# Hybrid block: two FFNs around pooling and state-space mixing

A Trainium2 kernel in Tile, and a series of changes to it. Each change is traced through the code, then its result is given.

The kernel keeps activations feature-major in two token halves of 512 and 576 columns and runs an FFN, a mixing stage with pooling and a state-space scan, and a second FFN. TensorE multiplies float32r high and low parts in three passes into PSUM; the FFN output product in `second` is built from seven block products, taken in the order of `ORDER2`, whose results `add` accumulates into the SBUF tiles `C[m, h]`. Side work such as operand fetches, sums, normalisation and spills runs as Python generators, which `tick()` steps when the estimated TensorE time `pe[0]` reaches their due time, so it is interleaved while the code is traced. SBUF tiles share a fixed number of slots per tag, and intermediates go through DRAM tiles such as `xq`, `xspill` and `convd`. The framework derives semaphore waits from the traced order of accesses.

## The inputs

The reference program's inputs, by name, type and shape:

~~~text
x_prompt: float32 [1, 1024, 1024]
x_sample: float32 [8, 8, 1024]
state_pool: float32 [1, 8, 15, 1024]
state_conv: float32 [1, 8, 3, 3072]
state_ssm: float32 [1, 8, 32, 64, 128]
norm_ffn1: float32 [1, 1024]
ffn1_w_in: float32 [1, 1024, 5632]
ffn1_w_out: float32 [1, 2816, 1024]
norm_mix: float32 [1, 1024]
w_in: float32 [1, 1024, 8224]
pool_w_group: float32 [1, 4, 256, 256]
pool_scale: float32 [1, 1024]
pool_w_out: float32 [1, 1024, 1024]
conv_w: float32 [1, 4, 3072]
conv_b: float32 [1, 3072]
dt_bias: float32 [1, 32]
a_log: float32 [1, 32]
d_skip: float32 [1, 32]
ssd_norm: float32 [1, 2048]
ssd_w_out: float32 [1, 2048, 1024]
w_o: float32 [1, 1024, 1024]
norm_ffn2: float32 [1, 1024]
ffn2_w_in: float32 [1, 1024, 5632]
ffn2_w_out: float32 [1, 2816, 1024]
norm_final: float32 [1024]
~~~

## The kernel

This version passes the check below. Parts that the changes do not touch are left out, as marked.

~~~python
from contextlib import ExitStack
import concourse.bass as bass
import concourse.tile as tile
from concourse import mybir
from concourse.masks import make_identity
from concourse._compat import with_exitstack
F32 = mybir.dt.float32
F32R = mybir.dt.float32r
I32 = mybir.dt.int32
AF = mybir.ActivationFunctionType
ALU = mybir.AluOpType
P = 128
D = 1024
KD = D // P
FF = 2816
NFF = FF // P
SEQ = 1024
NB, NT = 8, 8
NS = NB * NT
EPS = 1e-6
HIST = 15
CH = 128
NH, NG, HPG, HD, DS = 32, 4, 8, 64, 128
CONVD = 3072
OFF_U, OFF_Z, OFF_X, OFF_B, OFF_C = 0, 1024, 3072, 5120, 5632
OFF_DT, OFF_G0, OFF_G1 = 6144, 6176, 7200
HALVES = (0, 1)
NTOK = (512, 576)
PIECES = (((0, 512),), ((0, 288), (288, 576)), ((0, 256),), ((256, 576),))
HALF_OF = (0, 1, 1, 1)
NPAIR = (256, 288)
N_ACT, N_PAIR, N_BIG, N_PD = 42, 8, 3, 4
N_RAW, N_W = 6, 3
N_FX, N_S, N_PDF = 17, 4, 6
N_PLAIN, N_APART = (3, 2), 1
N_GATE = (6, 4)
PRODUCTS = (("1", 0), ("2", 1), ("6", 0), ("5", 2), ("7", 0), ("3", 2), ("4", 0))
N_FP = 4
STEP = (5.0, 3.8)
STEP_S = 1.0
POST, RIPE = 1.0, 3.0
GP = (1.5, 1.2)
HN_AT, HN_PACE = 3.0, 3.2
MP = 2.0
R_WAIT0 = 3.5
R_WAIT = 0.5
F_Y = 0.5
X1_AT = 4.0
T_AT, T_PACE = 2.0, 1.5
TURN_AT, CONST_AT = 60.0, 40.0
HP, HP_ST, HP_EV, HP_SC = 40, 0, 60, 80
SETS = (((0,), (1,), (2,), (3,)), ((0, 1), (2,), (3,)))
PART_AT, PART_W, PART_PACE = 20.0, 4.0, 3.0
NKK, NQ, NA = NFF // 2, 272, 32
ORDER2 = "4251736"
BLOCKS2 = {"1": ((0, 0), (1, 1)), "2": ((0, 1), (1, 1)), "3": ((0, 0),), "4": ((1, 1),), "5": ((0, 0), (1, 0)),
           "6": ((0, 1), (0, 0)), "7": ((1, 0), (1, 1))}
MINUS2 = "67"
INTO2 = {"1": ((0, 0, 1), (1, 1, 1)), "2": ((1, 0, 1), (1, 1, -1)), "3": ((0, 1, 1), (1, 1, 1)),
         "4": ((0, 0, 1), (1, 0, 1)), "5": ((0, 0, -1), (0, 1, 1)), "6": ((1, 1, 1),), "7": ((0, 0, 1),)}
IN_PAIRS = "457"
LO_POOL = "36"
X_AT, X_PACE = 5.0, 2.2
SUM_PACE = 1.5
@with_exitstack
def tile_hybrid_pool_ssd_macaron(
    ctx: ExitStack,
# ... lines 68 to 74 left out
):
    nc = tc.nc
    V, S, T, G = nc.vector, nc.scalar, nc.tensor, nc.gpsimd
    dma = nc.sync.dma_start
    cp = ctx.enter_context(tc.tile_pool(name="const", bufs=1))
    sp = ctx.enter_context(tc.tile_pool(name="work", bufs=2))
    dp = ctx.enter_context(tc.tile_pool(name="dram", bufs=1, space=bass.MemoryType.DRAM))
    uid = [0]
    def nm(s):
        uid[0] += 1
        return f"{s}_{uid[0]}"
    def act(shape=(P, 576), dt=F32, name="a"):
        return sp.tile(list(shape), dt, tag="act", bufs=N_ACT, name=nm(name))
    def pair(n, name="hl"):
        t = sp.tile([P, 2, 576], F32R, tag="pair", bufs=N_PAIR, name=nm(name))
        return t[:, 0, :n], t[:, 1, :n], t
    stage = {}
    def open_stage(name, npd):
        st = ExitStack()
        stage["p"] = st.enter_context(tc.tile_pool(name=name, bufs=2))
        stage["ps"] = st.enter_context(tc.tile_pool(name=name + "_psum", bufs=8, space=bass.MemoryType.PSUM))
        stage["npd"], stage["name"] = npd, name
        return st
    def big(dt=F32, name="b"):
        return stage["p"].tile([P, 4, 576], dt, tag="big", bufs=N_BIG, name=nm(name))
    def small(shape, name="s", bufs=2, dt=F32, pool=None):
        return (pool or stage["p"]).tile(list(shape), dt, tag=name, bufs=bufs, name=nm(name))
    def fx(dt=F32, name="x"):
        if stage["name"] == "mix":
            return act((P, 576), dt, name)
        return stage["p"].tile([P, 592], dt, tag="fx", bufs=N_FX, name=nm(name))
    def psum(tag="ps", name="ps"):
        npd = stage["npd"]
        return stage["ps"].tile([P, 512], F32, tag=tag, bufs=npd if tag == "pd" else 8 - npd, name=nm(name))
# ... lines 109 to 111 left out
        def __init__(self, gen, delay):
            self.gen, self.due, self.done = gen, pe[0] + delay, False
        def step(self):
            try:
                self.due = pe[0] + (next(self.gen) or 0.0)
            except StopIteration:
                self.done = True
                chains.remove(self)
    def start(gen, delay=0.0):
        c = Chain(gen, delay)
        chains.append(c)
        return c
    def later(delay, fn):
        def g():
            fn()
            return
            yield
        return start(g(), delay)
    def hold_back(d):
        for c in chains:
            c.due += d
    def finish(c):
        while not c.done:
            c.step()
    def tick():
        while chains:
            c = min(chains, key=lambda q: q.due)
            if c.due > pe[0]:
                return
            c.step()
    def mm(out, lhsT, rhs, start=True, stop=True, free=False):
        T.matmul(out, lhsT, rhs, start=start, stop=stop, skip_group_check=free)
        pe[0] += max(out.free_size(), 64) / 2400.0 * (1 if rhs.dtype == F32R else 4)
    def tr(out, in_, idn):
        T.transpose(out, in_, idn)
        pe[0] += 0.107
    def const(shape, src, name):
        t = cp.tile(list(shape), F32, tag=name, name=name)
        nc.scalar.dma_start(t, src)
        return t
    ident = cp.tile([P, P], F32, tag="ident", name="ident")
    make_identity(nc, ident)
    ones = cp.tile([P, P], F32, tag="ones", name="ones")
    G.memset(ones, 1.0)
    mhalf = cp.tile([P, 8], F32, tag="mhalf", name="mhalf")
    G.memset(mhalf, -0.5)
    rows = []
    def row_vec(src1d, n):
        rows.append((src1d, n))
        return sum(r[1] for r in rows[:-1])
# ... lines 162 to 172 left out
    cols = cp.tile([P, nr], F32, tag="cols", name="cols")
# ... lines 174 to 184 left out
    tri = cp.tile([P, P], F32, tag="tri", name="tri")
    strict = cp.tile([P, P], F32, tag="strict", name="strict")
    tri_s = cp.tile([NS, NS], F32, tag="tri_s", name="tri_s")
    strict_s = cp.tile([NS, NS], F32, tag="strict_s", name="strict_s")
    bsel = cp.tile([NS, NB], F32, tag="bsel", name="bsel")
    bsel3 = cp.tile([96, 4], F32, tag="bsel3", name="bsel3")
    invcnt = cp.tile([P, 16], F32, tag="invcnt", name="invcnt")
    dtb = cp.tile([NH, 1], F32, tag="dtb", name="dtb")
    Abc = cp.tile([P, NH], F32, tag="Abc", name="Abc")
    Dcol = cp.tile([P, 16], F32, tag="Dcol", name="Dcol")
# ... lines 195 to 214 left out
    xspill = [[dp.tile([P, NTOK[h]], F32, tag=f"xs{h}_{m}", name=f"xspill{h}_{m}") for m in range(KD)] for h in HALVES]
    accd = [[dp.tile([P, NTOK[h]], F32, tag=f"ac{h}_{m}", name=f"accd{h}_{m}") for m in range(KD)] for h in HALVES]
    acs_d = [dp.tile([4, NH, CH], F32, tag=f"acsd{h}", name=f"acsd{h}") for h in HALVES]
    acs_sd = dp.tile([NH, NS], F32, tag="acssd", name="acssd")
    cd_sd = dp.tile([NH, NB], F32, tag="cdsd", name="cdsd")
    dtd_sd = dp.tile([NS, NH], F32, tag="dtdsd", name="dtdsd")
    def spill(name, n):
        return [[dp.tile([P, NTOK[h]], F32, tag=f"{name}{h}_{k}", name=f"{name}{h}_{k}") for k in range(n)] for h in HALVES]
    convd, zd, gd, dhd, dld = (spill(*a) for a in (("cv", 24), ("zd", 16), ("gd", 16), ("dh", KD), ("dl", KD)))
    xnd = [dp.tile([P, NTOK[0]], F32, tag=f"xn{k}", name=f"xnd{k}") for k in range(KD)]
    dtp = [dp.tile([P, 576], F32, tag=f"dtp{h}", name=f"dtp{h}") for h in HALVES]
    ahead = {}
    def hold(t, src):
        G.tensor_copy(t[:1, :1], src)
    def load_w(w, k0, nk, c0, ncol=P, behind=None, keep=False):
        if (k0, c0) in ahead:
            return ahead.pop((k0, c0))
        if (w.tensor.name, k0, c0) in parted:
            nth[0] += 1
            out = []
            for t, src in zip(("wh", "wl"), parted[w.tensor.name, k0, c0]):
                if nth[0] % 2:
                    o = sp.tile([P, 4 * P], F32, tag="wraw", bufs=N_RAW, name=nm(t)).bitcast(F32R)
                else:
                    o = sp.tile([P, 4 * P], F32R, tag=t, bufs=N_W, name=nm(t))
# ... lines 240 to 243 left out
        raw, wh, wl = (sp.tile([P, 4 * P], d, tag=t, bufs=n, name=nm(t))[:, : nk * ncol]
                       for t, d, n in (("wraw", F32, N_RAW), ("wh", F32R, N_W), ("wl", F32R, N_W)))
        if behind is not None:
            hold(raw, behind)
        dma(raw.rearrange("p (k c) -> p k c", c=ncol),
            w[k0 * P : (k0 + nk) * P, c0 : c0 + ncol].rearrange("(k p) c -> p k c", p=P))
        with tc.high_priority(hp[0]):
            S.activation(wh, raw, AF.Copy)
            V.tensor_tensor(wl, raw, wh.bitcast(F32), op=ALU.subtract)
        if keep:
            to = [dp.tile([P, nk * P], F32, tag=nm("part"), name=nm("part")) for _ in range(2)]
            for a, b in zip(to, (wh, wl)):
                dma(a, b.bitcast(F32))
            parted[w.tensor.name, k0, c0] = to
        return wh.rearrange("p (k c) -> p k c", c=ncol), wl.rearrange("p (k c) -> p k c", c=ncol)
    parted, nth = {}, [0]
    def part(w, chunks, wait=PART_W, pace=PART_PACE):
        for k0, nk, c0 in chunks:
# ... lines 262 to 265 left out
            a = fx(F32R, "ph")[:, : nk * P]
            split(t, a, t.bitcast(F32R))
            to = [dp.tile([P, nk * P], F32, tag=nm("part"), name=nm("part")) for _ in range(2)]
            dma(to[0], a.bitcast(F32))
            dma(to[1], t)
            parted[w.tensor.name, k0, c0] = to
            yield pace
    def products(out, Wh, Wl, kk, cs, xs, k, nk):
        for ps_, (W, lo_) in enumerate(((Wh, False), (Wh, True), (Wl, False))):
            for (h, fh, fl), pts in zip(xs, out):
                X = (fl if lo_ else fh)[k]
                for pt, (a, b) in zip(pts, PIECES[h]):
                    mm(pt[:, : b - a], W[:, kk, cs], X[:, a:b],
                       start=(k == 0 and ps_ == 0), stop=(k == nk - 1 and ps_ == 2))
    def banks(xs, tag, name):
        return [[psum(tag, name) for _ in PIECES[x[0]]] for x in xs]
    def dense(w, rk0, nk, c0, xs, tag="pd", name="pd", keep=False):
        out = banks(xs, tag, name)
        for kb in range(0, nk, 4):
            n4 = min(4, nk - kb)
            wh, wl = load_w(w, rk0 + kb, n4, c0, keep=keep and xs[0][0] == 0)
            for kk in range(n4):
                products(out, wh, wl, kk, slice(0, P), xs, kb + kk, nk)
                tick()
        return out
    def dense2(w, rk0, c0, xs, tags=("pd", "pd"), name="pd"):
        wh, wl = load_w(w, rk0, 2, c0, 2 * P)
        for j in range(2):
            out = banks(xs, tags[j], name)
            for k in range(2):
                products(out, wh, wl, k, slice(j * P, (j + 1) * P), xs, k, 2)
            yield out
            tick()
    def split(src, hi, lo, scale=1.0):
        S.activation(hi, src, AF.Identity, scale=scale)
        if isinstance(scale, float) and scale == 1.0:
            V.tensor_tensor(lo, src, hi.bitcast(F32), op=ALU.subtract)
        else:
            V.scalar_tensor_tensor(lo, src, scale, hi.bitcast(F32), op0=ALU.mult, op1=ALU.subtract)
    def rsqrt(r, ss):
        G.tensor_tensor(r, ss, mhalf[: ss.shape[0], : ss.shape[1]], op=ALU.pow)
    def along(out, r, i, n=P):
        tr(out, r[:n, i : i + 1].broadcast_to([n, P]), ident[:n, :n])
    def rstd(tiles, h, count, out, pace=1.0):
        N = NTOK[h]
# ... lines 311 to 346 left out
    def scaled(out, pts, h, r):
        for pt, (a, b) in zip(pts, PIECES[h]):
            V.tensor_tensor(out[:, a:b], pt[:, : b - a], r[:, a:b], op=ALU.mult)
    def func(out, pts, h, f, scale=1.0):
        for pt, (a, b) in zip(pts, PIECES[h]):
            S.activation(out[:, a:b], pt[:, : b - a], f, scale=scale)
    def wino_weights(w, ka, kb, nk, ca, cb, raws=None):
# ... lines 354 to 356 left out
        def add(a, b, op, name):
            t = stage["p"].tile([P, 4 * P], F32, tag="wsum", bufs=N_S, name=nm(name))[:, : nk * P]
            with tc.high_priority(hp[0]):
                G.tensor_tensor(t, a, b, op=op)
            return t
        def parts(a):
            wh, wl = (sp.tile([P, 4 * P], F32R, tag=t, bufs=N_W, name=nm(t))[:, : nk * P] for t in ("wh", "wl"))
            with tc.high_priority(hp[0]):
                S.activation(wh, a, AF.Copy)
                V.tensor_tensor(wl, a, wh.bitcast(F32), op=ALU.subtract)
            return wh.rearrange("p (k c) -> p k c", c=P), wl.rearrange("p (k c) -> p k c", c=P)
# ... lines 368 to 378 left out
    def wino_raw(w, ka, kb, nk, ca, cb):
        out = []
        for k0, c0 in ((ka, ca), (kb, ca), (ka, cb), (kb, cb)):
            raw = sp.tile([P, 4 * P], F32, tag="wraw", bufs=N_RAW, name=nm("wraw"))[:, : nk * P]
            dma(raw.rearrange("p (k c) -> p k c", c=P), w[k0 * P : (k0 + nk) * P, c0 : c0 + P].rearrange("(k p) c -> p k c", p=P))
            out.append(raw)
        return out
    def wino(weights, nk, xs, after, beside=True):
        banks = [[None] * 3 for _ in xs]
        for (p, b), (wh, wl) in zip(PRODUCTS, weights):
            for i, (h, X) in enumerate(xs):
# ... lines 390 to 408 left out
                tick()
    def combine(h, xn, hi, lo, hl, X, pace):
        n = NPAIR[h]
        f, s_ = slice(0, n), slice(n, 2 * n)
# ... lines 413 to 416 left out
        def sub(out, a, b):
            G.tensor_tensor(out, a, b, op=ALU.subtract)
# ... lines 419 to 445 left out
    def ffn_in(wi, ff, xs):
        out = {}
        def after0(p, i, bk):
            A, B, C = bk
# ... lines 450 to 456 left out
            def halves(o, x):
                G.tensor_tensor(o, x[:, f], x[:, s_], op=ALU.add)
# ... lines 459 to 482 left out
        def after(p, i, bk):
            h = xs[i][0]
            if h == 0:
                return after0(p, i, bk)
            n = NPAIR[h]
            A, B, C = (b[:, :n] if b is not None else None for b in bk)
            if p == "1":
                t = fx(name="t")
                out[i] = o = {"g": fx(name="g"), "t1": t[:, :n], "t5": t[:, :n], "t2": t[:, n : 2 * n]}
                S.copy(o["t1"], A)
                return
            o = out[i]
            g1, g2 = o["g"][:, :n], o["g"][:, n : 2 * n]
            if p == "2":
                V.tensor_tensor(g1, B, o["t1"], op=ALU.add)
                S.activation(g1, g1, AF.Silu)
            elif p == "6":
                S.copy(o["t2"], A)
            elif p == "5":
                S.copy(o["t5"], C)
            elif p == "7":
                V.tensor_tensor(o["t5"], A, o["t5"], op=ALU.add)
            elif p == "3":
                V.tensor_tensor(g2, C, o["t2"], op=ALU.add)
                S.activation(g2, g2, AF.Silu)
            else:
                V.tensor_tensor(g1, g1, A, op=ALU.mult)
                G.tensor_tensor(g2, g2, o["t5"], op=ALU.mult)
                produced(ff, h, o["g"])
        wino(wino_weights(wi, 0, 4, 4, ff * P, FF + ff * P), 4, xs, after)
    def ffn_in_plain(wi, ff, x):
# ... lines 514 to 516 left out
        for kb in (0, 4):
            ws = [load_w(wi, kb, 4, c0 + ff * P) for c0 in (0, FF)]
            for kk in range(4):
                for pts, (wh, wl) in zip((pg, pu), ws):
                    products([pts], wh, wl, kk, slice(0, P), [x], kb + kk, KD)
                    tick()
        func(g, pg, h, AF.Silu)
# ... lines 524 to 528 left out
    def produced(ff, h, g, spilled=False):
        made[ff, h] = None if spilled else g
        kk, odd = divmod(ff, 2)
        if odd:
            if h == 1:
                dma(xq["5"][kk], g[:, NA : NA + 2 * NQ])
        elif h == 0:
            dma(xq["2"][kk][:, :512], g[:, :512])
        else:
            dma(xq["2"][kk][:, 512 : 512 + NA], g[:, :NA])
        if odd and all((2 * kk + i, q) in made for i in range(2) for q in HALVES):
            summing.append(start(sums(kk), SUM_PACE))
    def sums(kk):
        t = {}
        for i in range(2):
            for h in HALVES:
                g = made.pop((2 * kk + i, h))
                if g is None:
                    g = fx(name="gr")
                    dma(g[:, : NTOK[h]], hdram[h][2 * kk + i])
                    yield 2.0
                t[i, h] = g
        late_ = []
        e0, e1, o0, o1 = t[0, 0], t[0, 1], t[1, 0], t[1, 1]
        a, s, b0, b1, n = slice(0, 512), slice(512, 512 + NA), slice(NA, NA + 512), slice(NA + 512, 2 * NA + 512), 2 * NQ
        def both(p, out, x0, x1, y, op):
            G.tensor_tensor(out[:, a], x0[:, a], y[:, b0], op=op)
            G.tensor_tensor(out[:, s], x1[:, :NA], y[:, b1], op=op)
            late_.append((xq[p][kk], out[:, :n]))
        def keep():
            while len(late_) > 1:
                dma(*late_.pop(0))
        both("7", fx(name="s7"), o0, o1, o1, ALU.add)
        yield SUM_PACE
        G.tensor_tensor(o0[:, a], o0[:, a], e0[:, a], op=ALU.subtract)
        G.tensor_tensor(o0[:, s], o1[:, :NA], e1[:, :NA], op=ALU.subtract)
        late_.append((xq["4"][kk], o0[:, :n]))
        yield SUM_PACE
        keep()
        both("6", fx(name="s6"), e0, e1, e1, ALU.add)
        yield SUM_PACE
        keep()
        both("1", fx(name="s1"), e0, e1, o1, ALU.add)
        yield SUM_PACE
        keep()
        G.tensor_tensor(e1[:, NA : NA + n], e1[:, NA : NA + n], o1[:, NA : NA + n], op=ALU.subtract)
        late_.append((xq["3"][kk], e1[:, NA : NA + n]))
        yield SUM_PACE
        keep()
        yield SUM_PACE
        dma(*late_.pop(0))
    def operands(prep, plain):
        X, behind = [{}, {}], []
        for h in HALVES:
            finish(prep[h][0])
            x = prep[h][1][0]
            gen = combine(h, x[3], x[1], x[2], x[4], X[h], T_PACE)
            def first(gen):
                for p in gen:
                    if p is None:
                        return
                    yield p
            c = start(first(gen), T_AT)
            plain(x[:3])
            behind.append(start(rest(c, gen)))
        for c in behind:
            finish(c)
        return X
    def ffn(wi, wo, prep, after, half=None, side=None):
        def plain(x):
            for ff in range(N_PLAIN[x[0]]):
                ffn_in_plain(wi, ff, x)
        X = operands(prep, plain)
        if side:
            side = start(side, PART_AT)
        for ff in range(N_PLAIN[1], N_PLAIN[0]):
            ffn_in(wi, ff, [(1, X[1])])
# ... lines 606 to 610 left out
        if side:
            finish(side)
        second(wo, after, half)
    def second_weights(wo, p, kp, n2, m0):
        raws = []
        for x, y in BLOCKS2[p]:
            raw = sp.tile([P, 4 * P], F32, tag="wraw", bufs=N_RAW, name=nm("wraw"))[:, : n2 * 2 * P]
            c0 = (4 * y + m0) * P
            dma(raw.rearrange("p (k c) -> p k c", c=2 * P),
                wo.rearrange("(k t p) c -> p t k c", t=2, p=P)[:, x, kp : kp + n2, c0 : c0 + 2 * P])
            raws.append(raw)
        with tc.high_priority(hp[0]):
            if len(raws) > 1:
                s = stage["p"].tile([P, 4 * P], F32, tag="wsum", bufs=N_S, name=nm("ws"))[:, : n2 * 2 * P]
                G.tensor_tensor(s, raws[0], raws[1], op=ALU.subtract if p in MINUS2 else ALU.add)
            else:
                s = raws[0]
            wh, wl = (sp.tile([P, 4 * P], F32R, tag=t, bufs=N_W, name=nm(t))[:, : n2 * 2 * P] for t in ("wh", "wl"))
            S.activation(wh, s, AF.Copy)
            V.tensor_tensor(wl, s, wh.bitcast(F32), op=ALU.subtract)
        return [t.rearrange("p (k c) -> p k c", c=2 * P) for t in (wh, wl)]
    def second(wo, after, half):
        X, C = {p: [] for p in ORDER2}, {}
        n = 2 * NQ
        def fetch_x(p, kks, pace):
            for kk in kks:
                if p in IN_PAIRS and kk < N_PAIR:
                    a, t, _ = pair(576, "hp")
                    t = t.bitcast(F32)
                else:
                    t, a = act((P, 576), F32, "hr"), act((P, 576), F32R, "hh")
                dma(t[:, :n], xq[p][kk])
                S.activation(a[:, :n], t[:, :n], AF.Identity)
                (G if p in LO_POOL else V).tensor_tensor(t[:, :n].bitcast(F32R), t[:, :n], a[:, :n].bitcast(F32), op=ALU.subtract)
                X[p].append((a, t.bitcast(F32R)))
                yield pace
        def residual(ms):
            for m in ms:
                for h in HALVES:
                    C[m, h] = fx(name="x")
                    dma(C[m, h][:, : NTOK[h]], xspill[h][m])
                yield 1.0
        def add(pt, m, side, c, sign):
            if side:
                to = [(1, NA + NQ * c, 0, NQ)]
            else:
                to = [(0, 0, 0, NQ)] if c == 0 else [(0, NQ, 0, NQ - NA), (1, 0, NQ - NA, NA)]
            for h, at, of, w in to:
                o = C[m, h][:, at : at + w]
                V.scalar_tensor_tensor(o, pt[:, of : of + w], 0.5 * sign, o, op0=ALU.mult, op1=ALU.add)
        finish(start(fetch_x(ORDER2[0], range(NKK - 1), 0.0)))
        ahead = None
        for at, p in enumerate(ORDER2):
            if ahead:
                finish(ahead)
            if at + 1 < len(ORDER2):
                last = at + 2 == len(ORDER2)
                ahead = start(fetch_x(ORDER2[at + 1], range(NKK), 1.6 if last else X_PACE), 14.0 if last else X_AT if at else 8.0)
            for m0 in (0, 2):
                pts = [[psum("pd", "po") for _ in range(2)] for _ in range(2)]
                for kp in range(0, NKK, 2):
                    n2 = min(2, NKK - kp)
                    W2 = second_weights(wo, p, kp, n2, m0)
                    for j in range(2):
                        for k in range(n2):
                            xh, xl = X[p][kp + k]
                            for i, (w, x) in enumerate(((0, xh), (0, xl), (1, xh))):
                                for c in range(2):
                                    mm(pts[j][c][:, :NQ], W2[w][:, k, j * P : (j + 1) * P], x[:, c * NQ : (c + 1) * NQ],
                                       start=kp + k == 0 and i == 0, stop=kp + k == NKK - 1 and i == 2)
                            tick()
                    if at == 0 and kp == 2:
                        while summing:
                            finish(summing.pop())
                        if m0 == 0:
                            finish(start(fetch_x(p, range(NKK - 1, NKK), 0.0)))
                        res = start(residual((0, 4, 1, 5) if m0 == 0 else (2, 6, 3, 7)))
                if at == 0:
                    finish(res)
                with tc.high_priority(HP_EV):
                    for j in range(2):
                        for c in range(2):
                            for y, side, sign in INTO2[p]:
                                add(pts[j][c], 4 * y + m0 + j, side, c, sign)
            if p == "7":
                after(0, [C[m, 0] for m in range(KD)])
            if p == "3" and half:
                half(1, [C[m, 1] for m in range(KD)])
        after(1, [C[m, 1] for m in range(KD)])
    def rest(c, gen):
        finish(c)
        yield from gen
    xq = {p: [dp.tile([P, 2 * NQ], F32, tag=f"xq{p}_{k}", name=f"xq{p}_{k}") for k in range(NKK)] for p in ORDER2}
    hdram = [[dp.tile([P, NTOK[h]], F32, tag=f"hd{h}_{k}", name=f"hd{h}_{k}") for k in range(NFF)] for h in HALVES]
    def blocks_of(h):
        bl = [(x_prompt[0, (4 * h + i) * P : (4 * h + i + 1) * P, :], i * P, P) for i in range(4)]
        if h == 1:
            bl.append((x_sample.rearrange("b t d -> (b t) d"), 512, NS))
        return bl
    def load_x(h, out):
        N = NTOK[h]
        blocks = blocks_of(h)
        nb = len(blocks)
        ss = small((P, 4, 5), "xss", 2)
        if h == 1:
            G.memset(ss, 1.0)
        raws = []
        for src, _, c in blocks:
            raws.append([])
            for q in range(2):
                t = act((P, 512), name="xin")
                if h == 1:
                    hold(t, late[0][:1, 0, :1])
                dma(t[:c, :], src[:, q * 512 : (q + 1) * 512])
                raws[-1].append(t)
        late.append(ss)
        yield X1_AT if h else 0.2
# ... lines 728 to 741 left out
        if h == 1:
            pq = psum("ps", "pxs")
            for k in range(KD):
                mm(pq[:, k * NS : (k + 1) * NS], raws[4][k // 4][:NS, (k % 4) * P : (k % 4 + 1) * P], dg[4][:NS, :NS])
        hi, lo, xn, hl = [None] * KD, [None] * KD, [None] * KD, [None] * KD
        for k in range(KD):
            pt = psum("ps", "ptx")
            for i in range(4):
                mm(pt[:, i * P : (i + 1) * P], raws[i][k // 4][:, (k % 4) * P : (k % 4 + 1) * P], dg[i])
            x = fx(name="xn") if k >= 4 else act((P, 576), name="xn")
            a, b, both = (act((P, 576), F32R, "hi"), act((P, 576), F32R, "lo"), None) if h else pair(576)
            g = cols[:, i_g1 + k : i_g1 + k + 1]
            S.activation(x[:, :512], pt, AF.Copy, scale=g)
# ... lines 755 to 759 left out
            (G if k % 2 else V).tensor_tensor(b[:, :N], x[:, :N], a[:, :N].bitcast(F32), op=ALU.subtract)
            hi[k], lo[k], xn[k], hl[k] = a, b, x, both
            yield 0.9
        out.append((h, hi, lo, xn, hl))
    def turn_x(h):
        for q in range(2):
            x = [fx(name="xr") for _ in range(4)]
            for src, c0, c in blocks_of(h):
                t = fx(name="xin2")
                dma(t[:c, :512], src[:, q * 512 : (q + 1) * 512])
                yield 7.0
                pt = psum("ps", "ptr")
                for k in range(4):
                    tr(pt[:, k * P : k * P + c], t[:c, k * P : (k + 1) * P], ident[:c, :c])
                for k in range(4):
                    (V.tensor_copy if k % 2 else S.copy)(x[k][:, c0 : c0 + c], pt[:, k * P : k * P + c])
                yield 2.0
            for k in range(4):
                dma(xspill[h][q * 4 + k], x[k][:, : NTOK[h]])
    def norm_parts(xt, h, gi, out, pace=1.0, away=None):
        N = NTOK[h]
        rr = []
        yield from rstd([t[:, :N] for t in xt], h, D, rr, pace)
        hi, lo, xn, hl = [], [], [], []
        for k in range(KD):
            x = fx(name="xn") if k >= 4 and not away else act((P, 576), name="xn")
            a, b, both = (act((P, 576), F32R, "hi"), act((P, 576), F32R, "lo"), None) if h else pair(576)
            V.scalar_tensor_tensor(x[:, :N], xt[k][:, :N], cols[:, gi + k : gi + k + 1], rr[0], op0=ALU.mult, op1=ALU.mult)
            split(x[:, :N], a[:, :N], b[:, :N])
            hi.append(a)
            lo.append(b)
            xn.append(x)
            hl.append(both)
            yield pace
            if away:
                dma(away[k], x[:, :N])
        out.append((h, hi, lo, xn, hl))
    wi1 = ffn1_w_in[0]
    prep1m = [None, None]
    def after1(h, xt):
        o = []
        if h == 0:
            prep1m[0] = start(norm_parts(xt, 0, i_gm, o, HN_PACE, xnd), HN_AT), o
        def away():
            for m in range(KD):
                dma(xspill[h][m], xt[m][:, : NTOK[h]])
                yield 2.0
        start(away(), 5.0)
        if h == 1:
            finish(prep1m[0][0])
            _, hi, lo, _, hl = prep1m[0][1][0]
            xn = [fx(name="xn") if k >= 4 else act((P, 576), name="xn") for k in range(KD)]
            for k in (0, 4, 1, 5, 2, 6, 3, 7):
                dma(xn[k][:, : NTOK[0]], xnd[k])
            prep1m[0][1][0] = (0, hi, lo, xn, hl)
            prep1m[1] = start(norm_parts(xt, 1, i_gm, o, 1.2), 0.5), o
    def mix_dt(h, xs):
        N = NTOK[h]
# ... lines 818 to 887 left out
    uhist = cp.tile([P, KD, HIST], F32, tag="uhist", name="uhist")
    chist = cp.tile([P, 24, 3], F32, tag="chist", name="chist")
    W = w_in[0]
    BASE = {"c": OFF_X, "u": OFF_U, "z": OFF_Z, "g": OFF_G0}
    BEFORE = {"c": 3, "u": HIST, "z": 0, "g": 0}
    work, hists, poster, hurry = [], {}, [None], [False]
    def post(gen):
        work.append((pe[0] + RIPE, gen))
    def post_gate(h, i, x):
        S.activation(x, x, AF.Tanh, scale=0.5)
        dma(gd[h][i], x)
        yield POST
    def post_z(h, i, x):
        S.activation(x, x, AF.Silu)
        dma(zd[h][i], x)
        yield POST
    def post_conv(h, ct, raw, new):
        N = NTOK[h]
# ... lines 906 to 926 left out
    def post_u(h, k, raw, smp):
        N = NTOK[h]
# ... lines 929 to 972 left out
    def done(kind, i, h, raw):
        H, N = BEFORE[kind], NTOK[h]
# ... lines 975 to 999 left out
    def ct0(i):
        return 16 + i % 4 if i >= 16 else i // 2
# ... lines 1002 to 1025 left out
    def proj_pair(kind, ia, ib, xs):
# ... lines 1027 to 1044 left out
        def after(p, i, bk):
            h = xs[i][0]
            n = NPAIR[h]
            f, s_ = slice(0, n), slice(n, 2 * n)
            if p == "1":
                new = act if len(xs) == 1 else fx
                out[i] = {"a": new(name="ra"), "b": new(name="rb")}
            o = out[i]
            a, b = o["a"], o["b"]
            af, as_, bf, bs = a[:, H : H + n], a[:, H + n : H + 2 * n], b[:, H : H + n], b[:, H + n : H + 2 * n]
            A, B, C = bk
            with tc.high_priority(HP):
                leave(p, h, n, o, af, as_, bf, bs, A, B, C)
            if p == "3":
                done(kind, ia, h, a)
            elif p == "4":
                done(kind, ib, h, b)
        def leave(p, h, n, o, af, as_, bf, bs, *bk):
            A, B, C = (x[:, :n] if x is not None else None for x in bk)
# ... lines 1064 to 1078 left out
    def in_proj(prep):
# ... lines 1080 to 1088 left out
        X = operands(prep, plain)
        both = [(h, X[h]) for h in HALVES]
        last = [False]
        def worker():
            while work or not last[0]:
                if work and (last[0] or hurry[0] or work[0][0] <= pe[0]):
                    yield from work.pop(0)[1]
                else:
                    yield 1.0
# ... lines 1098 to 1116 left out
    def load_d(h, k):
        out = []
        for src in (dhd, dld):
            t = act((P, NTOK[h]), F32R, "d")
            dma(t.bitcast(F32), src[h][k])
            out.append(t)
        return out
# ... lines 1124 to 1132 left out
    def turn():
        for h in HALVES:
            yield from turn_x(h)
# ... lines 1136 to 1139 left out
    def side():
        yield from part(ffn2_w_in[0], [(kb, 4, c0 + ff * P) for ff in range(N_PLAIN[0]) for kb in (0, 4) for c0 in (0, FF)])
        yield from part(w_o[0], [(kb, 4, m * P) for m in range(KD) for kb in (0, 4)])
# ... lines 1143 to 1148 left out
    def reload(h):
        t = []
        for m in range(KD):
            x_ = act((P, NTOK[h]), name="xr")
            dma(x_, xspill[h][m])
            t.append(x_)
        return t
    def pool_branch():
        f = [([None] * KD, [None] * KD) for h in HALVES]
        d = ahead_d
        def fetch_d(gi):
            for h in HALVES:
                for k in (2 * gi, 2 * gi + 1):
                    if k not in d[h]:
                        d[h][k] = load_d(h, k)
# ... lines 1164 to 1183 left out
        for m in range(KD):
# ... lines 1185 to 1195 left out
            for h in HALVES:
# ... lines 1197 to 1199 left out
                dma(accd[h][m], ts[h])
    def spread(Bf, xs4):
        out = []
        for i in range(2):
# ... lines 1204 to 1226 left out
    def ssd_a(h, g, c, Bf, Cf, xs4, dts, h0s):
        dt, acs, dtd, cd, cdp = dts
        smp = c == 4
        L = NS if smp else CH
# ... lines 1231 to 1289 left out
    UNITS = [(pr, bh) for bh in range(2) for pr in range(4)]
    def load_state(g, u):
        gp = g * 4 + u[0]
        t = act((P, 4, P), name="h0")
        dma(t, state_ssm[0, u[1] * 4 : u[1] * 4 + 4, 2 * gp : 2 * gp + 2].rearrange("b h p n -> (h p) b n"))
        return t
    def ssd_b(h, g, c, a, hold, Cf, y4, dts, h0s):
        dt, acs, dtd, cd, cdp = dts
        abs_, xp, xd, ea, btok, L, tok = a
# ... lines 1299 to 1305 left out
            def turn(h0):
                pt = psum("ps", "ph0T")
                for b in range(4):
                    tr(pt[:, b * P : (b + 1) * P], h0[:, b, :], ident)
                hT = act((P, 4, P), name="h0T")
                S.copy(hT.rearrange("p b n -> p (b n)"), pt)
                return hT
# ... lines 1313 to 1343 left out
        elif not first:
            po = psum("ps", "pyo")
            for pr in range(4):
                mm(po[:, pr * L : (pr + 1) * L], hold[:, pr * P : (pr + 1) * P], Cf[:, tok])
        py = psum("ps", "pyd")
        for i in range(HPG):
# ... lines 1350 to 1355 left out
        else:
# ... lines 1357 to 1359 left out
            G.tensor_tensor(ysl, ysl, ea, op=ALU.add)
    def ssd_st(h, g, c, a, dts):
        cd = dts[3]
        btok, xd = a[4], a[2]
        hc = c * NH + g * HPG
        hold = hstate[g]
        if c == 4:
            return None
        pst = psum("ps", "pst")
        mm(pst, btok, xd)
        hn_ = act((P, 512), name="hst")
        with tc.high_priority(HP_ST):
            if hold is None:
                S.copy(hn_, pst)
            else:
                G.tensor_tensor(hn_.rearrange("p (h d) -> p h d", d=HD), hold.rearrange("p (h d) -> p h d", d=HD),
                                cd[:, hc : hc + HPG].unsqueeze(2).broadcast_to([P, HPG, HD]), op=ALU.mult)
                V.tensor_tensor(hn_, hn_, pst, op=ALU.add)
        hstate[g] = hn_
        return hold
    def ssd_group(h, g, Bf, Cf, xs4, dts, zs):
        y4 = xs4
        prev, h0s = None, {}
        step = STEP[h]
        for c in range(4 + h):
            ga = ssd_a(h, g, c, Bf, Cf, xs4, dts, h0s)
            next(ga)
            if c == 3:
                for j in range(4):
                    z = act((P, NTOK[h]), name="z")
                    dma(z, zd[h][g * 4 + j])
                    zs.append(z)
            yield step
            if prev:
                prev += (ssd_st(h, g, *prev, dts),)
            a = yield from ga
            yield step
            if prev:
                yield from ssd_b(h, g, *prev, Cf, y4, dts, h0s)
            prev = (c, a)
        yield step
        yield from ssd_b(h, g, *prev, ssd_st(h, g, *prev, dts), Cf, y4, dts, h0s)
        if h == 1:
            pt = psum("ps", "pfin")
            for j in range(4):
                tr(pt[:, j * P : (j + 1) * P], hstate[g][:, j * P : (j + 1) * P], ident)
            fo = act((P, 512), name="fin")
            S.copy(fo, pt)
            dma(new_ssm_p[0, 0, g * HPG : (g + 1) * HPG].rearrange("(q h) p n -> (h p) q n", h=2),
                fo.rearrange("p (q n) -> p q n", n=P))
    def gating(h, g, y4, zs, out):
        N = NTOK[h]
        for j in range(4):
            (G if j % 2 and (h, g) != (1, NG - 1) else V).tensor_tensor(y4[:, j, :N], y4[:, j, :N], zs[j], op=ALU.mult)
            yield GP[0]
        rr = []
        yield from rstd([y4[:, j, :N] for j in range(4)], h, 512, rr, GP[0])
        while h * NG + g - 2 >= freed[0]:
            yield 1.0
        yh, yl = [], []
        for j in range(4):
            a, b, _ = pair(N, "yhl")
            V.tensor_tensor(y4[:, j, :N], y4[:, j, :N], rr[0], op=ALU.mult)
            split(y4[:, j, :N], a, b, cols[:, i_sn + g * 4 + j : i_sn + g * 4 + j + 1])
            yh.append(a)
            yl.append(b)
            yield GP[1]
        out.append((h, yh, yl))
        yield 7
    freed = [0]
    def fetch(h, g):
        N = NTOK[h]
        Bf, Cf = (small((P, 576), "bc", 4)[:, :N] for _ in range(2))
        xs4 = big(name="xs4")
        dma(Bf, convd[h][16 + g])
        dma(Cf, convd[h][20 + g])
        for j in range(4):
            dma(xs4[:, j, :N], convd[h][4 * g + j])
        return Bf, Cf, xs4
    def fetch_dts(h):
        t = small((P, 576), "dts", 2)
        dma(t, dtp[h])
        n = (4 + h) * NH
        cdp = dtd3 = None
        if h == 1:
            dtd3 = small((96, 2, NH), "dtd3", 1)
            for i in range(3):
                dma(dtd3[i * 32 : (i + 1) * 32], dtd_sd.rearrange("(b t) h -> t b h", b=2))
            cdp = small((P, 16, NB), "cdp", 1)
            csrc = cd_sd.rearrange("(q h) b -> h q b", h=2)
            for hh in range(2):
                dma(cdp[hh * HD : (hh + 1) * HD], csrc[hh].partition_broadcast(HD))
        return [t[:, :n], t[:, 160 : 160 + n], t[:, 320:448], t[:, 448:576], (cdp, dtd3)]
    gated = {}
    def scan():
        todo = [(h, g) for h in HALVES for g in range(NG)]
        dts = [fetch_dts(0)]
        cur = fetch(*todo[0])
        for i, (h, g) in enumerate(todo):
            if (h, g) == (0, 1):
                dts.append(fetch_dts(1))
            nxt = fetch(*todo[i + 1]) if i + 1 < len(todo) else None
            yn, zs = [], []
            yield from ssd_group(h, g, *cur, dts[h], zs)
            gated[h, g] = start(gating(h, g, cur[2], zs, yn), GP[1]), yn
            cur = nxt
    cs = start(scan())
    cs.step()
    def scanned(h, g):
        while (h, g) not in gated:
            cs.step()
        finish(gated[h, g][0])
        return gated[h, g][1][0]
    def ynorm(h, gs):
        ys = [scanned(h, g) for g in gs]
        return h, sum((y[1] for y in ys), []), sum((y[2] for y in ys), [])
    def ssd_out(h, gs, acc):
        yn = ynorm(h, gs)
        for m in range(KD):
            pb = dense(ssd_w_out[0], gs[0] * 4, 4 * len(gs), m * P, [yn], name="pso")[0]
            if gs[0] == 0:
                acc[m] = act((P, NTOK[h]), name="acc2")
            with tc.high_priority(HP_EV):
                for pt, (a, b) in zip(pb, PIECES[h]):
                    if gs[0] == 0:
                        S.copy(acc[m][:, a:b], pt[:, : b - a])
                    else:
                        V.tensor_tensor(acc[m][:, a:b], acc[m][:, a:b], pt[:, : b - a], op=ALU.add)
        freed[0] += len(gs)
    def merge(h, gs, acc):
        N = NTOK[h]
# ... lines 1491 to 1518 left out
    def out_proj(h, mh, ml):
        N = NTOK[h]
# ... lines 1521 to 1608 left out
    xf = []
    def half2(g, xt):
        finish(fin[-1])
        xf.append(xt)
        fin.append(start(final_head(g)))
    def after2(g, xt):
        if g == 0:
            def whole():
                xf.append(xt)
                yield from final_head(0)
                yield from final(0)
            fin.append(start(whole(), 2.0))
            return
        finish(fin[-1])
        fin.append(start(final(g)))
# ... lines 1624 to 1627 left out
_INS = ['x_prompt', 'x_sample', 'state_pool', 'state_conv', 'state_ssm', 'norm_ffn1', 'ffn1_w_in',
# ... lines 1629 to 1631 left out
_OUTS = [((1, 1024, 1024), 'float32'), ((8, 8, 1024), 'float32'), ((1, 1, 15, 1024), 'float32'),
# ... lines 1633 to 1646 left out
def kernel(**inputs):
# ... lines 1648 to 1655 left out
    for name, a in named:
        arrays[f"in_{name}_dram"] = a
        args.append(nc.dram_tensor(f"in_{name}_dram", a.shape, _mybir.dt.from_np(a.dtype), kind="ExternalInput").ap())
    for i, (shape, dtype) in enumerate(_OUTS):
        dt = _mybir.dt.from_np(_np.dtype(dtype))
        args.append(nc.dram_tensor(f"out_{i}_dram", shape, dt, kind="ExternalOutput").ap())
# ... lines 1662 to 1666 left out
~~~

## The check

Each version is built for the chip and then run in the instruction-level simulator with its race detector on. The run must end, and the outputs must be finite and agree with the reference within bounds. A version can fail by a data race (a PSUM bank conflict among them), a semaphore race, a deadlock, NaN or inf, wrong values, a read of memory that it has not written, or a refusal by the build. The simulator fills memory that was never written with NaN and refuses most reads of bytes that still belong to an earlier tile. Tile gives a tile its slot at its first write; tiles of one tag take their slots in the order in which the code first writes them, while other ready work may be reordered; a deadlock over slots is found when the kernel is built.

## Change 1, to the kernel above

~~~diff
--- before.py
+++ after.py
@@ -40,7 +40,7 @@
 STEP_S = 1.0
 POST, RIPE = 1.0, 3.0
 GP = (1.5, 1.2)
-HN_AT, HN_PACE = 3.0, 3.2
+HN_AT, HN_PACE = 3.0, 2.0
 MP = 2.0
 R_WAIT0 = 3.5
 R_WAIT = 0.5
@@ -52,13 +52,13 @@
 SETS = (((0,), (1,), (2,), (3,)), ((0, 1), (2,), (3,)))
 PART_AT, PART_W, PART_PACE = 20.0, 4.0, 3.0
 NKK, NQ, NA = NFF // 2, 272, 32
-ORDER2 = "4251736"
+ORDER2 = "2517436"
 BLOCKS2 = {"1": ((0, 0), (1, 1)), "2": ((0, 1), (1, 1)), "3": ((0, 0),), "4": ((1, 1),), "5": ((0, 0), (1, 0)),
            "6": ((0, 1), (0, 0)), "7": ((1, 0), (1, 1))}
 MINUS2 = "67"
 INTO2 = {"1": ((0, 0, 1), (1, 1, 1)), "2": ((1, 0, 1), (1, 1, -1)), "3": ((0, 1, 1), (1, 1, 1)),
          "4": ((0, 0, 1), (1, 0, 1)), "5": ((0, 0, -1), (0, 1, 1)), "6": ((1, 1, 1),), "7": ((0, 0, 1),)}
-IN_PAIRS = "457"
+IN_PAIRS = "214"
 LO_POOL = "36"
 X_AT, X_PACE = 5.0, 2.2
 SUM_PACE = 1.5
@@ -548,35 +548,24 @@
                     dma(g[:, : NTOK[h]], hdram[h][2 * kk + i])
                     yield 2.0
                 t[i, h] = g
-        late_ = []
         e0, e1, o0, o1 = t[0, 0], t[0, 1], t[1, 0], t[1, 1]
         a, s, b0, b1, n = slice(0, 512), slice(512, 512 + NA), slice(NA, NA + 512), slice(NA + 512, 2 * NA + 512), 2 * NQ
         def both(p, out, x0, x1, y, op):
             G.tensor_tensor(out[:, a], x0[:, a], y[:, b0], op=op)
             G.tensor_tensor(out[:, s], x1[:, :NA], y[:, b1], op=op)
-            late_.append((xq[p][kk], out[:, :n]))
-        def keep():
-            while len(late_) > 1:
-                dma(*late_.pop(0))
+            dma(xq[p][kk], out[:, :n])
+        both("6", fx(name="s6"), e0, e1, e1, ALU.add)
+        yield SUM_PACE
         both("7", fx(name="s7"), o0, o1, o1, ALU.add)
+        yield SUM_PACE
+        both("1", fx(name="s1"), e0, e1, o1, ALU.add)
         yield SUM_PACE
         G.tensor_tensor(o0[:, a], o0[:, a], e0[:, a], op=ALU.subtract)
         G.tensor_tensor(o0[:, s], o1[:, :NA], e1[:, :NA], op=ALU.subtract)
-        late_.append((xq["4"][kk], o0[:, :n]))
+        dma(xq["4"][kk], o0[:, :n])
         yield SUM_PACE
-        keep()
-        both("6", fx(name="s6"), e0, e1, e1, ALU.add)
-        yield SUM_PACE
-        keep()
-        both("1", fx(name="s1"), e0, e1, o1, ALU.add)
-        yield SUM_PACE
-        keep()
         G.tensor_tensor(e1[:, NA : NA + n], e1[:, NA : NA + n], o1[:, NA : NA + n], op=ALU.subtract)
-        late_.append((xq["3"][kk], e1[:, NA : NA + n]))
-        yield SUM_PACE
-        keep()
-        yield SUM_PACE
-        dma(*late_.pop(0))
+        dma(xq["3"][kk], e1[:, NA : NA + n])
     def operands(prep, plain):
         X, behind = [{}, {}], []
         for h in HALVES:
@@ -659,13 +648,12 @@
                 o = C[m, h][:, at : at + w]
                 V.scalar_tensor_tensor(o, pt[:, of : of + w], 0.5 * sign, o, op0=ALU.mult, op1=ALU.add)
         finish(start(fetch_x(ORDER2[0], range(NKK - 1), 0.0)))
-        ahead = None
+        ahead = start(fetch_x(ORDER2[0], range(NKK - 1, NKK), 0.0))
         for at, p in enumerate(ORDER2):
-            if ahead:
-                finish(ahead)
+            finish(ahead)
             if at + 1 < len(ORDER2):
                 last = at + 2 == len(ORDER2)
-                ahead = start(fetch_x(ORDER2[at + 1], range(NKK), 1.6 if last else X_PACE), 14.0 if last else X_AT if at else 8.0)
+                ahead = start(fetch_x(ORDER2[at + 1], range(NKK), 1.6 if last else X_PACE), 14.0 if last else X_AT)
             for m0 in (0, 2):
                 pts = [[psum("pd", "po") for _ in range(2)] for _ in range(2)]
                 for kp in range(0, NKK, 2):
@@ -682,9 +670,7 @@
                     if at == 0 and kp == 2:
                         while summing:
                             finish(summing.pop())
-                        if m0 == 0:
-                            finish(start(fetch_x(p, range(NKK - 1, NKK), 0.0)))
-                        res = start(residual((0, 4, 1, 5) if m0 == 0 else (2, 6, 3, 7)))
+                        res = start(residual(range(4, KD) if m0 == 0 else range(4)))
                 if at == 0:
                     finish(res)
                 with tc.high_priority(HP_EV):
@@ -767,7 +753,7 @@
             for src, c0, c in blocks_of(h):
                 t = fx(name="xin2")
                 dma(t[:c, :512], src[:, q * 512 : (q + 1) * 512])
-                yield 7.0
+                yield 4.0
                 pt = psum("ps", "ptr")
                 for k in range(4):
                     tr(pt[:, k * P : k * P + c], t[:c, k * P : (k + 1) * P], ident[:c, :c])
@@ -790,9 +776,9 @@
             lo.append(b)
             xn.append(x)
             hl.append(both)
-            yield pace
             if away:
                 dma(away[k], x[:, :N])
+            yield pace
         out.append((h, hi, lo, xn, hl))
     wi1 = ffn1_w_in[0]
     prep1m = [None, None]
@@ -800,11 +786,8 @@
         o = []
         if h == 0:
             prep1m[0] = start(norm_parts(xt, 0, i_gm, o, HN_PACE, xnd), HN_AT), o
-        def away():
-            for m in range(KD):
-                dma(xspill[h][m], xt[m][:, : NTOK[h]])
-                yield 2.0
-        start(away(), 5.0)
+        for m in range(KD):
+            dma(xspill[h][m], xt[m][:, : NTOK[h]])
         if h == 1:
             finish(prep1m[0][0])
             _, hi, lo, _, hl = prep1m[0][1][0]
~~~

The change reorders `ORDER2`, `IN_PAIRS` and the steps of `sums`, fetches all of the first product's operands up front, and alters several paces and spill points. Two things are to be checked: whether `sums` reads `o0` and `e1` for every other sum before overwriting them, and whether every product that adds into `C[m, 0]` has done so when `after(0, ...)` is called.

The new `sums` runs "6", "7", "1", "4", "3". The first three read `e0` and `e1`, then `o0` and `o1`, then `e0`, `e1` and `o1`, and write fresh `fx` tiles. Only then does "4" overwrite `o0`, and "3" after it needs only `e1` and `o1`. The part of `e1` that `produced` sends to `xq["2"]` is `g[:, :NA]`, outside the columns that "3" overwrites. The operands are intact.

In `INTO2` the middle number is `side`, and side 0 adds into `C[m, 0]`: products "1", "2", "4", "5" and "7". `ORDER2 = "2517436"` puts "7" fourth and "4" fifth, while the call still stands under `if p == "7":`. Four of five additions have been traced there.

In the first FFN `after1` at once traces eight writes of `xt[m]` to `xspill[0][m]`; the additions of "4", which cover all eight `m`, are traced a trip later and wait for those reads. In the second FFN `whole` is due 2.0 µs on, while "4" adds only after 132 matmuls of 272 columns, about 15 µs. The first 512 prompt rows lack product "4", so their values are wrong.

Verdict: it gives wrong values.

Result: the version gave wrong values.

~~~text
output 0 (1, 1024, 1024): relative error 5.741e-01 (under 2e-2 is asked for); farthest at (0, 460, 505): 1.9213004112243652 for -2.3882253170013428
output 1 (8, 8, 1024): relative error 1.663e-06 (under 2e-2 is asked for); farthest at (7, 5, 834): 1.347273826599121 for 1.3472659587860107
output 2 (1, 1, 15, 1024): relative error 6.576e-07 (under 2e-2 is asked for); farthest at (0, 0, 1, 207): 2.935055732727051 for 2.93505859375
output 3 (1, 1, 3, 3072): relative error 6.689e-07 (under 2e-2 is asked for); farthest at (0, 0, 0, 1118): -0.7844538688659668 for -0.7844566106796265
output 4 (1, 1, 32, 64, 128): relative error 3.426e-03 (under 2e-2 is asked for); farthest at (0, 0, 16, 38, 91): 0.17907419800758362 for 0.17087408900260925
[cut]
~~~

## Change 2, to the kernel above

~~~diff
--- before.py
+++ after.py
@@ -40,7 +40,7 @@
 STEP_S = 1.0
 POST, RIPE = 1.0, 3.0
 GP = (1.5, 1.2)
-HN_AT, HN_PACE = 3.0, 3.2
+HN_AT, HN_PACE = 3.0, 2.0
 MP = 2.0
 R_WAIT0 = 3.5
 R_WAIT = 0.5
@@ -52,13 +52,13 @@
 SETS = (((0,), (1,), (2,), (3,)), ((0, 1), (2,), (3,)))
 PART_AT, PART_W, PART_PACE = 20.0, 4.0, 3.0
 NKK, NQ, NA = NFF // 2, 272, 32
-ORDER2 = "4251736"
+ORDER2 = "2517436"
 BLOCKS2 = {"1": ((0, 0), (1, 1)), "2": ((0, 1), (1, 1)), "3": ((0, 0),), "4": ((1, 1),), "5": ((0, 0), (1, 0)),
            "6": ((0, 1), (0, 0)), "7": ((1, 0), (1, 1))}
 MINUS2 = "67"
 INTO2 = {"1": ((0, 0, 1), (1, 1, 1)), "2": ((1, 0, 1), (1, 1, -1)), "3": ((0, 1, 1), (1, 1, 1)),
          "4": ((0, 0, 1), (1, 0, 1)), "5": ((0, 0, -1), (0, 1, 1)), "6": ((1, 1, 1),), "7": ((0, 0, 1),)}
-IN_PAIRS = "457"
+IN_PAIRS = "214"
 LO_POOL = "36"
 X_AT, X_PACE = 5.0, 2.2
 SUM_PACE = 1.5
@@ -548,35 +548,24 @@
                     dma(g[:, : NTOK[h]], hdram[h][2 * kk + i])
                     yield 2.0
                 t[i, h] = g
-        late_ = []
         e0, e1, o0, o1 = t[0, 0], t[0, 1], t[1, 0], t[1, 1]
         a, s, b0, b1, n = slice(0, 512), slice(512, 512 + NA), slice(NA, NA + 512), slice(NA + 512, 2 * NA + 512), 2 * NQ
         def both(p, out, x0, x1, y, op):
             G.tensor_tensor(out[:, a], x0[:, a], y[:, b0], op=op)
             G.tensor_tensor(out[:, s], x1[:, :NA], y[:, b1], op=op)
-            late_.append((xq[p][kk], out[:, :n]))
-        def keep():
-            while len(late_) > 1:
-                dma(*late_.pop(0))
+            dma(xq[p][kk], out[:, :n])
+        both("6", fx(name="s6"), e0, e1, e1, ALU.add)
+        yield SUM_PACE
         both("7", fx(name="s7"), o0, o1, o1, ALU.add)
+        yield SUM_PACE
+        both("1", fx(name="s1"), e0, e1, o1, ALU.add)
         yield SUM_PACE
         G.tensor_tensor(o0[:, a], o0[:, a], e0[:, a], op=ALU.subtract)
         G.tensor_tensor(o0[:, s], o1[:, :NA], e1[:, :NA], op=ALU.subtract)
-        late_.append((xq["4"][kk], o0[:, :n]))
+        dma(xq["4"][kk], o0[:, :n])
         yield SUM_PACE
-        keep()
-        both("6", fx(name="s6"), e0, e1, e1, ALU.add)
-        yield SUM_PACE
-        keep()
-        both("1", fx(name="s1"), e0, e1, o1, ALU.add)
-        yield SUM_PACE
-        keep()
         G.tensor_tensor(e1[:, NA : NA + n], e1[:, NA : NA + n], o1[:, NA : NA + n], op=ALU.subtract)
-        late_.append((xq["3"][kk], e1[:, NA : NA + n]))
-        yield SUM_PACE
-        keep()
-        yield SUM_PACE
-        dma(*late_.pop(0))
+        dma(xq["3"][kk], e1[:, NA : NA + n])
     def operands(prep, plain):
         X, behind = [{}, {}], []
         for h in HALVES:
@@ -659,13 +648,12 @@
                 o = C[m, h][:, at : at + w]
                 V.scalar_tensor_tensor(o, pt[:, of : of + w], 0.5 * sign, o, op0=ALU.mult, op1=ALU.add)
         finish(start(fetch_x(ORDER2[0], range(NKK - 1), 0.0)))
-        ahead = None
+        ahead = start(fetch_x(ORDER2[0], range(NKK - 1, NKK), 0.0))
         for at, p in enumerate(ORDER2):
-            if ahead:
-                finish(ahead)
+            finish(ahead)
             if at + 1 < len(ORDER2):
                 last = at + 2 == len(ORDER2)
-                ahead = start(fetch_x(ORDER2[at + 1], range(NKK), 1.6 if last else X_PACE), 14.0 if last else X_AT if at else 8.0)
+                ahead = start(fetch_x(ORDER2[at + 1], range(NKK), 1.6 if last else X_PACE), 14.0 if last else X_AT)
             for m0 in (0, 2):
                 pts = [[psum("pd", "po") for _ in range(2)] for _ in range(2)]
                 for kp in range(0, NKK, 2):
@@ -682,9 +670,7 @@
                     if at == 0 and kp == 2:
                         while summing:
                             finish(summing.pop())
-                        if m0 == 0:
-                            finish(start(fetch_x(p, range(NKK - 1, NKK), 0.0)))
-                        res = start(residual((0, 4, 1, 5) if m0 == 0 else (2, 6, 3, 7)))
+                        res = start(residual(range(4, KD) if m0 == 0 else range(4)))
                 if at == 0:
                     finish(res)
                 with tc.high_priority(HP_EV):
@@ -692,7 +678,7 @@
                         for c in range(2):
                             for y, side, sign in INTO2[p]:
                                 add(pts[j][c], 4 * y + m0 + j, side, c, sign)
-            if p == "7":
+            if p == "4":
                 after(0, [C[m, 0] for m in range(KD)])
             if p == "3" and half:
                 half(1, [C[m, 1] for m in range(KD)])
@@ -767,7 +753,7 @@
             for src, c0, c in blocks_of(h):
                 t = fx(name="xin2")
                 dma(t[:c, :512], src[:, q * 512 : (q + 1) * 512])
-                yield 7.0
+                yield 4.0
                 pt = psum("ps", "ptr")
                 for k in range(4):
                     tr(pt[:, k * P : k * P + c], t[:c, k * P : (k + 1) * P], ident[:c, :c])
@@ -790,9 +776,9 @@
             lo.append(b)
             xn.append(x)
             hl.append(both)
-            yield pace
             if away:
                 dma(away[k], x[:, :N])
+            yield pace
         out.append((h, hi, lo, xn, hl))
     wi1 = ffn1_w_in[0]
     prep1m = [None, None]
@@ -800,11 +786,8 @@
         o = []
         if h == 0:
             prep1m[0] = start(norm_parts(xt, 0, i_gm, o, HN_PACE, xnd), HN_AT), o
-        def away():
-            for m in range(KD):
-                dma(xspill[h][m], xt[m][:, : NTOK[h]])
-                yield 2.0
-        start(away(), 5.0)
+        for m in range(KD):
+            dma(xspill[h][m], xt[m][:, : NTOK[h]])
         if h == 1:
             finish(prep1m[0][0])
             _, hi, lo, _, hl = prep1m[0][1][0]
~~~

The change reorders `ORDER2`, `IN_PAIRS` and `sums`, moves the `after(0, ...)` call to product `"4"`, fetches the first operands up front, and alters paces and spills. Two things are to be checked: whether all additions into `C[m, 0]` precede `after(0, ...)`, and whether every `xq["2"]` tile is written before `fetch_x` reads it ahead of the `summing` chains' finish.

In `INTO2` the middle number is `side`, and side 0 reaches `C[m, 0]`: products "1", "2", "4", "5" and "7". `ORDER2 = "2517436"` runs them as 2, 5, 1, 7, 4, and `if p == "4":` stands behind both `m0` passes and their `add` calls. Products "3" and "6" have side 1 only, where `to` names half 1 alone. `C[m, 0]` is therefore complete at the call, and no later product writes it.

`produced` itself writes `xq["2"][kk]`: 512 columns from half 0 and `NA` = 32 from half 1, together the 544 that `fetch_x` reads. `xq["5"]` is written there too. `second(wo, after, half)` is the last line of `ffn`, behind that work, so neither fetch depends on `sums`. The Trainium skill, in "DMA: Bandwidth & Descriptors", says a dependent DMA must wait on the first one's semaphore; the framework places that wait from the traced write and read.

"1" is the first operand made by `sums`; its fetch starts in the trip `at == 1`, after `while summing:` has emptied the list in trip 0.

Verdict: it passes the check.

Result: the version passed the check.

## Change 3, to the kernel above

~~~diff
--- before.py
+++ after.py
@@ -1377,7 +1377,7 @@
                 V.tensor_tensor(hn_, hn_, pst, op=ALU.add)
         hstate[g] = hn_
         return hold
-    def ssd_group(h, g, Bf, Cf, xs4, dts, zs):
+    def ssd_group(h, g, Bf, Cf, xs4, dts, zs, behind=None):
         y4 = xs4
         prev, h0s = None, {}
         step = STEP[h]
@@ -1390,6 +1390,8 @@
                     dma(z, zd[h][g * 4 + j])
                     zs.append(z)
             yield step
+            if c == 2 and behind:
+                behind()
             if prev:
                 prev += (ssd_st(h, g, *prev, dts),)
             a = yield from ga
@@ -1458,11 +1460,16 @@
         for i, (h, g) in enumerate(todo):
             if (h, g) == (0, 1):
                 dts.append(fetch_dts(1))
-            nxt = fetch(*todo[i + 1]) if i + 1 < len(todo) else None
+            nxt = []
+            def ahead_g():
+                if i + 1 < len(todo):
+                    nxt.append(fetch(*todo[i + 1]))
+            if i:
+                ahead_g()
             yn, zs = [], []
-            yield from ssd_group(h, g, *cur, dts[h], zs)
+            yield from ssd_group(h, g, *cur, dts[h], zs, None if i else ahead_g)
             gated[h, g] = start(gating(h, g, cur[2], zs, yn), GP[1]), yn
-            cur = nxt
+            cur = nxt[0] if nxt else None
     cs = start(scan())
     cs.step()
     def scanned(h, g):
~~~

The change delays the scan's fetch of the second group's inputs from before the first `ssd_group` to its chunk `c == 2`, through a callback. Two things are to be checked: whether `nxt` holds the right group's tiles whenever `cur = nxt[0]` runs, and whether the later first writes of `bc` and `big` tiles still find slots without a circular wait.

`ahead_g` reads `i` and `nxt` of the running trip of `scan`. In trip 0, `range(4 + h)` has four chunks, so `c == 2` occurs once and the callback fetches `todo[1]` while `scan` is suspended in `yield from ssd_group`, with `i` still 0. Trips 1 to 6 call `ahead_g()` before `ssd_group` and pass `None`. In trip 7 the test `i + 1 < len(todo)` is 8 < 8, the list stays empty and `cur` becomes `None` with no trip left. Each `cur = nxt[0]` is the tuple for `todo[i + 1]`.

A `fetch` writes two of four `bc` tiles and one of `N_BIG` = 3 `big` tiles. At the callback group 0 holds two and one, so group 1 finds two `bc` slots and a second `big` slot. Group 2's fetch follows the whole `ssd_group` of group 0, whose last `ssd_b` is the last reader of its `Cf`; both `bc` slots are released by earlier work, and its `xs4` takes the third `big` slot. Among these fetches the first writes keep the order 0, 1, 2, and group 1 is read only from trip 1 on.

Verdict: it passes the check.

Result: the version passed the check.

## Change 4, on top of change 2

~~~diff
--- before.py
+++ after.py
@@ -776,9 +776,9 @@
             lo.append(b)
             xn.append(x)
             hl.append(both)
+            yield pace
             if away:
                 dma(away[k], x[:, :N])
-            yield pace
         out.append((h, hi, lo, xn, hl))
     wi1 = ffn1_w_in[0]
     prep1m = [None, None]
@@ -786,8 +786,11 @@
         o = []
         if h == 0:
             prep1m[0] = start(norm_parts(xt, 0, i_gm, o, HN_PACE, xnd), HN_AT), o
-        for m in range(KD):
-            dma(xspill[h][m], xt[m][:, : NTOK[h]])
+        def away():
+            for m in range(KD):
+                dma(xspill[h][m], xt[m][:, : NTOK[h]])
+                yield 2.0
+        start(away(), 5.0)
         if h == 1:
             finish(prep1m[0][0])
             _, hi, lo, _, hl = prep1m[0][1][0]
~~~

The change moves the write to `away[k]` in `norm_parts` back behind the yield and spreads `after1`'s writes to `xspill` over a delayed chain. Two things are to be checked: whether every write to `xnd` is issued before `after1` reads it back for the second half, and whether the `xt` tiles stay intact and reach `xspill` before anything reads it.

The write `dma(away[k], x[:, :N])` now runs when the generator resumes, with the same `k` and `x`. The eighth one runs on the resume after the last yield, before the chain can be done. For `h == 1`, `after1` calls `finish(prep1m[0][0])`, which steps until `done`, and only then traces `dma(xn[k][:, : NTOK[0]], xnd[k])`. All eight writes precede the reads, and the framework orders each pair on its DRAM tile. One `x` stays open over a yield, one of 42 `act` slots, and its last read is traced before the next `x`.

The tiles `xt[m]` are `C[m, h]`. In the version it starts from, `after(0, ...)` follows product "4"; "3" and "6" have only side 1 in `INTO2`, so neither writes `C[m, 0]`. The eight spills come due from 5.0 to about 20 µs later, while product "3" alone has 264 matmuls of 272 columns, 29.9 µs, with `tick()` between them. For half 1, `after(1, ...)` ends `second`, and no addition follows. The first FFN's `residual` has read `xspill` in trip 0; `out_proj`, `reload` and the second FFN's `residual` belong to work behind the input projection.

Verdict: it passes the check.

Result: the version passed the check.

## Change 5, on top of change 2

~~~diff
--- before.py
+++ after.py
@@ -648,12 +648,13 @@
                 o = C[m, h][:, at : at + w]
                 V.scalar_tensor_tensor(o, pt[:, of : of + w], 0.5 * sign, o, op0=ALU.mult, op1=ALU.add)
         finish(start(fetch_x(ORDER2[0], range(NKK - 1), 0.0)))
-        ahead = start(fetch_x(ORDER2[0], range(NKK - 1, NKK), 0.0))
+        ahead = None
         for at, p in enumerate(ORDER2):
-            finish(ahead)
+            if ahead:
+                finish(ahead)
             if at + 1 < len(ORDER2):
                 last = at + 2 == len(ORDER2)
-                ahead = start(fetch_x(ORDER2[at + 1], range(NKK), 1.6 if last else X_PACE), 14.0 if last else X_AT)
+                ahead = start(fetch_x(ORDER2[at + 1], range(NKK), 1.6 if last else X_PACE), 14.0 if last else X_AT if at else 8.0)
             for m0 in (0, 2):
                 pts = [[psum("pd", "po") for _ in range(2)] for _ in range(2)]
                 for kp in range(0, NKK, 2):
@@ -670,7 +671,9 @@
                     if at == 0 and kp == 2:
                         while summing:
                             finish(summing.pop())
-                        res = start(residual(range(4, KD) if m0 == 0 else range(4)))
+                        if m0 == 0:
+                            finish(start(fetch_x(p, range(NKK - 1, NKK), 0.0)))
+                        res = start(residual((0, 4, 1, 5) if m0 == 0 else (2, 6, 3, 7)))
                 if at == 0:
                     finish(res)
                 with tc.high_priority(HP_EV):
~~~

The change defers the first product's last operand fetch until the `summing` chains finish, delays the second product's prefetch, and reorders the `residual` loads. Two things are to be checked: whether `X["2"]` holds its last entry, with `act` slots available, before the matmuls index it, and whether `residual` has loaded every `C[m, h]` that `add` updates after each `m0` pass.

The opening fetch covers `range(NKK - 1)`, entries 0 to 9 of `X["2"]`. Entry 10 is first indexed at `kp` = 10, where `n2` is 1. The new `finish(start(fetch_x(p, range(NKK - 1, NKK), 0.0)))` runs at the end of the `kp == 2` step of the `m0 == 0` pass, with `p` = "2", four steps before that; `finish` drives it until the append is done. Its source is written in `produced`. Product "2" takes 8 pairs and 3 × 2 `act` tiles, and "5", outside `IN_PAIRS`, takes 22, so together they hold 28 of 42. In trip 0 `ahead` is `None` and skipped; from trip 1 on it names the started chain.

At `m0 == 0` `residual` loads `m` = 0, 4, 1, 5 for both halves, and `finish(res)` stands before the `add` loop. `INTO2["2"]` has `y` = 1 twice, so `add` updates `4 * y + m0 + j`: 4 and 5. At `m0 == 2` it loads 2, 6, 3, 7, and `add` updates 6 and 7. All 16 tiles exist before product "5". They fit the 17 `fx` slots, since `while summing:` has traced the last access of every sum first.

Verdict: it passes the check.

Result: the version passed the check.
